# A change to a kernel

A Trainium2 kernel in Tile for eight cores. Each change is traced through the code before it is run; then its result is given, and at the end why.

## The reference

~~~python
import math
import jax
import jax.numpy as jnp
from jax import lax
import numpy as np
D_MODEL = 2048
BATCH = 1
SEQ = 256
DEPTH = 2
N_MIXERS = 2
N_ATTN_LAYERS = (DEPTH + 1) // 2
N_CONV_LAYERS = DEPTH // 2
HEAD_DIM = 128
N_HEADS = D_MODEL // HEAD_DIM
N_KV_HEADS = 4
N_REP = N_HEADS // N_KV_HEADS
IDX_HEADS = 16
IDX_DIM = 64
TOPK_MAX = 256
Q_BLOCK = 128
CONV_WIDTH = 3
FFN_HIDDEN = int(math.ceil(8 * D_MODEL / 3 / 256) * 256)
ROPE_THETA = 10000.0
RMS_EPS = 1e-6
Q_COLS = N_HEADS * HEAD_DIM
KV_COLS = N_KV_HEADS * HEAD_DIM
QI_COLS = IDX_HEADS * IDX_DIM
ATTN_IN_COLS = Q_COLS + 2 * KV_COLS + QI_COLS + IDX_DIM + IDX_HEADS
ATTN_SPLITS = (Q_COLS, Q_COLS + KV_COLS, Q_COLS + 2 * KV_COLS,
               Q_COLS + 2 * KV_COLS + QI_COLS, Q_COLS + 2 * KV_COLS + QI_COLS + IDX_DIM)
kernel_name = "hybrid_dsa_shortconv_swiglu"
def _rmsnorm(x, g):
    xf = x.astype(jnp.float32)
    y = xf * lax.rsqrt(jnp.mean(xf * xf, axis=-1, keepdims=True) + RMS_EPS)
    return (y * g.astype(jnp.float32)).astype(x.dtype)
def _rope_tables(seq_len, dim):
    inv_freq = 1.0 / (ROPE_THETA ** (jnp.arange(0, dim, 2, dtype=jnp.float32) / dim))
    ang = jnp.arange(seq_len, dtype=jnp.float32)[:, None] * inv_freq[None, :]
    return jnp.cos(ang)[None, :, None, :], jnp.sin(ang)[None, :, None, :]
def _rope(x, cos, sin):
    xf = x.astype(jnp.float32)
    x1, x2 = jnp.split(xf, 2, axis=-1)
    out = jnp.concatenate([x1 * cos - x2 * sin, x2 * cos + x1 * sin], axis=-1)
    return out.astype(x.dtype)
def _dsa_mixer(h, w_in, q_norm, k_norm, w_out):
    B, S, _ = h.shape
    proj = h @ w_in
    q, k, v, qi, ki, wi = jnp.split(proj, ATTN_SPLITS, axis=-1)
    q = q.reshape(B, S, N_HEADS, HEAD_DIM)
    k = k.reshape(B, S, N_KV_HEADS, HEAD_DIM)
    v = v.reshape(B, S, N_KV_HEADS, HEAD_DIM)
    qi = qi.reshape(B, S, IDX_HEADS, IDX_DIM)
    ki = ki.reshape(B, S, 1, IDX_DIM)
    cos_h, sin_h = _rope_tables(S, HEAD_DIM)
    cos_i, sin_i = _rope_tables(S, IDX_DIM)
    q = _rope(_rmsnorm(q, q_norm), cos_h, sin_h)
    k = _rope(_rmsnorm(k, k_norm), cos_h, sin_h)
    qi = _rope(qi, cos_i, sin_i)
    ki = _rope(ki, cos_i, sin_i)[:, :, 0, :]
    wi = wi * (IDX_HEADS ** -0.5 * IDX_DIM ** -0.5)
    topk = min(TOPK_MAX, S // 4)
    key_pos = jnp.arange(S)
    batch_idx = jnp.arange(B)[:, None, None]
    scale = HEAD_DIM ** -0.5
    def block(qb):
        start = qb * Q_BLOCK
        tq = start + jnp.arange(Q_BLOCK)
        qi_b = lax.dynamic_slice_in_dim(qi, start, Q_BLOCK, axis=1)
        wi_b = lax.dynamic_slice_in_dim(wi, start, Q_BLOCK, axis=1)
        q_b = lax.dynamic_slice_in_dim(q, start, Q_BLOCK, axis=1)
        rel = jax.nn.relu(jnp.einsum('bqhd,bsd->bqhs', qi_b, ki).astype(jnp.float32))
        idx_score = jnp.einsum('bqhs,bqh->bqs', rel, wi_b.astype(jnp.float32))
        causal = key_pos[None, None, :] <= tq[None, :, None]
        idx_score = jnp.where(causal, idx_score, -jnp.inf)
        _, sel = lax.top_k(idx_score, topk)
        k_sel = k[batch_idx, sel]
        v_sel = v[batch_idx, sel]
        q_g = q_b.reshape(B, Q_BLOCK, N_KV_HEADS, N_REP, HEAD_DIM)
        logits = jnp.einsum('bqgrd,bqkgd->bqgrk', q_g, k_sel).astype(jnp.float32) * scale
        valid = (sel <= tq[None, :, None])[:, :, None, None, :]
        p = jax.nn.softmax(jnp.where(valid, logits, -jnp.inf), axis=-1).astype(v.dtype)
        o = jnp.einsum('bqgrk,bqkgd->bqgrd', p, v_sel)
        return o.reshape(B, Q_BLOCK, N_HEADS * HEAD_DIM)
    o = lax.map(block, jnp.arange(S // Q_BLOCK))
    o = jnp.transpose(o, (1, 0, 2, 3)).reshape(B, S, N_HEADS * HEAD_DIM)
    return o @ w_out
def _shortconv_mixer(h, w_in, conv_w, w_out):
    proj = h @ w_in
    b_gate, c_gate, u = jnp.split(proj, 3, axis=-1)
    z = c_gate * u
    zp = jnp.pad(z, ((0, 0), (CONV_WIDTH - 1, 0), (0, 0)))
    y = conv_w[0] * zp[:, :-2] + conv_w[1] * zp[:, 1:-1] + conv_w[2] * zp[:, 2:]
    return (b_gate * y) @ w_out
def _swiglu(h, w_gate, w_up, w_down):
    return (jax.nn.silu(h @ w_gate) * (h @ w_up)) @ w_down
def setup_float32(seed: int = 0) -> dict:
    key = jax.random.key(0)
    ks = jax.random.split(key, 16)
    f32 = jnp.float32
    def w(k, shape, fan_in):
        return jax.random.normal(k, shape, f32) * (fan_in ** -0.5)
    def gain(k, shape):
        return 1.0 + 0.02 * jax.random.normal(k, shape, f32)
    na, nc = N_ATTN_LAYERS, N_CONV_LAYERS
    return {
        "x": jax.random.normal(ks[0], (BATCH, SEQ, D_MODEL), f32),
        "attn_norm": gain(ks[1], (na, D_MODEL)),
        "attn_w_in": w(ks[2], (na, D_MODEL, ATTN_IN_COLS), D_MODEL),
        "attn_q_norm": gain(ks[3], (na, HEAD_DIM)),
        "attn_k_norm": gain(ks[4], (na, HEAD_DIM)),
        "attn_w_out": w(ks[5], (na, N_HEADS * HEAD_DIM, D_MODEL), N_HEADS * HEAD_DIM),
        "conv_norm": gain(ks[6], (nc, D_MODEL)),
        "conv_w_in": w(ks[7], (nc, D_MODEL, 3 * D_MODEL), D_MODEL),
        "conv_w": w(ks[8], (nc, CONV_WIDTH, D_MODEL), CONV_WIDTH),
        "conv_w_out": w(ks[9], (nc, D_MODEL, D_MODEL), D_MODEL),
        "ffn_norm": gain(ks[10], (DEPTH, D_MODEL)),
        "ffn_w_gate": w(ks[11], (DEPTH, D_MODEL, FFN_HIDDEN), D_MODEL),
        "ffn_w_up": w(ks[12], (DEPTH, D_MODEL, FFN_HIDDEN), D_MODEL),
        "ffn_w_down": w(ks[13], (DEPTH, FFN_HIDDEN, D_MODEL), FFN_HIDDEN),
    }
def reference_float32(x, attn_norm, attn_w_in, attn_q_norm, attn_k_norm, attn_w_out,
              conv_norm, conv_w_in, conv_w, conv_w_out,
              ffn_norm, ffn_w_gate, ffn_w_up, ffn_w_down):
    for i in range(DEPTH):
        j = i // N_MIXERS
        if i % N_MIXERS == 0:
            x = x + _dsa_mixer(_rmsnorm(x, attn_norm[j]), attn_w_in[j], attn_q_norm[j],
                               attn_k_norm[j], attn_w_out[j])
        else:
            x = x + _shortconv_mixer(_rmsnorm(x, conv_norm[j]), conv_w_in[j], conv_w[j], conv_w_out[j])
        x = x + _swiglu(_rmsnorm(x, ffn_norm[i]), ffn_w_gate[i], ffn_w_up[i], ffn_w_down[i])
    return x
_drawn_inputs = setup_float32
def setup_float32(seed=0):
    import zlib
    import numpy as np
    out = dict(_drawn_inputs(seed))
    spreads = {}
    factors = {'attn_q_norm': 8.0, 'attn_k_norm': 8.0, 'conv_norm': 2.828, 'ffn_norm': 3.277}
    for name, (base, spread) in spreads.items():
        noise = np.random.default_rng([zlib.crc32(name.encode()), seed]).standard_normal(out[name].shape)
        drawn = base * np.exp(spread * noise) if base else spread * noise
        out[name] = jnp.asarray(drawn.astype(out[name].dtype))
    for name, factor in factors.items():
        out[name] = (out[name] * factor).astype(out[name].dtype)
    return out
def setup_inputs():
    return {k: jnp.asarray(v).astype(jnp.bfloat16) for k, v in setup_float32(0).items()}
def reference(**inputs):
    out = reference_float32(**{k: v.astype(jnp.float32) for k, v in inputs.items()})
    return jax.tree.map(lambda v: v.astype(jnp.bfloat16), out)
~~~

## The kernel

This version passes the check below.

~~~python
import numpy as np
import concourse.bass as bass
from concourse import mybir
BF = mybir.dt.bfloat16
F32 = mybir.dt.float32
ACT = mybir.ActivationFunctionType
OP = mybir.AluOpType
AX = mybir.AxisListType
G8 = [list(range(8))]
ALL = ("core_a", "core_b", "hbm")
NEG = -1.0e30
EPS = 1e-6
def input_shard_spec():
    return {
        "attn_w_out": (None, None, ALL),
        "conv_w": (None, None, ALL),
        "conv_norm": (None, ALL),
        "conv_w_out": (None, None, ALL),
        "ffn_norm": (None, ALL),
        "ffn_w_gate": (None, None, ALL),
        "ffn_w_up": (None, None, ALL),
        "ffn_w_down": (None, None, ALL),
    }
def _tables():
    def cs(dim):
        inv = 1.0 / (np.float32(10000.0) ** (np.arange(0, dim, 2, dtype=np.float32) / np.float32(dim)))
        ang = np.arange(256, dtype=np.float32)[:, None] * inv[None, :].astype(np.float32)
        return np.cos(ang).astype(np.float32), np.sin(ang).astype(np.float32)
    ch, sh = cs(128)
    ci, si = cs(64)
    tab = np.concatenate([ch, sh, ci, -si, si], axis=1)
    return np.ascontiguousarray(tab.reshape(2, 128, 224).transpose(1, 0, 2)).astype(np.float32)
def kernel(tc, ins, outs):
    nc = tc.nc
    out = outs[0]
    sync = mybir.DependencyInfo(mybir.DependencyClass.Sync, mybir.DependencyReason.DATA)
    pid = nc.sync.partition_id()
    grp = pid // 2
    wdmas = []
    ncoll = [0]
    def coll(outs_, ins_, pattern, kind, inc=16, **kw):
        ncoll[0] += 1
        with tc.collective(replica_groups=G8, shared_outs=[outs_], sems=1, stream=f"c{ncoll[0] % 12}") as cc:
            cc.remote_dma_broadcast_einops(outs_, ins_, remote_sem=cc.sems[0], **{kind: pattern}, **kw)
            cc.wait_inc(cc.sems[0], inc, acquire=[outs_])
    def wload(dst, src, depth=3, slow=False):
        d = nc.sync.dma_start(out=dst, in_=src, allow_slow_non_contiguous=True) if slow else \
            nc.sync.dma_start(out=dst, in_=src)
        if len(wdmas) >= depth:
            tc.add_manual_dep(d.ins, wdmas[-depth].ins.name, sync, reason="throttle")
        wdmas.append(d)
        return d
    with (
        tc.sbuf_pool(name="const", bufs=1) as cp,
        tc.sbuf_pool(name="wts", bufs=1) as wp,
        tc.sbuf_pool(name="act", bufs=1) as ap,
        tc.psum_pool(name="psum", bufs=1) as pp,
        tc.manual_schedule(engines={mybir.EngineType.PE, mybir.EngineType.Activation, mybir.EngineType.DVE}),
    ):
        def ps(tag, bufs, dtype=F32, name=None):
            n = 512 if dtype == F32 else 1024
            return pp.tile([128, n], dtype, tag=tag, bufs=bufs, name=name or tag)
        tab_d = nc.inline_tensor(_tables(), name="ropetab")
        wsel_d = nc.inline_tensor(np.ascontiguousarray(np.broadcast_to(np.eye(16, dtype=np.float32), (128, 16, 16))),
                                  name="headpick")
        idn_d = nc.inline_tensor(np.eye(128, dtype=np.float32), name="identity")
        fill = cp.tile([128, 512], BF, name="fill")
        nc.vector.memset(fill[:], 0.0)
        gains = cp.tile([28, 128], BF, name="gains")
        nc.scalar.dma_start(out=gains[0:16, :], in_=ins["attn_norm"][0].rearrange("(k p) -> k p", p=128))
        ident_b = cp.tile([128, 128], BF, name="ident_b")
        ident_f = cp.tile([128, 128], F32, name="ident_f")
        nc.scalar.dma_start(out=ident_f[:], in_=idn_d[:])
        ones_f = cp.tile([128, 128], F32, name="ones_f")
        nc.vector.memset(ones_f[:], 1.0)
        pfill = pp.tile([128, 512], F32, name="pfill")
        def keep_warm(n, after=None):
            for _ in range(n):
                i = nc.tensor.matmul(pfill[:], lhsT=fill[:, 0:128], rhs=fill[:], start=True, stop=True)
                if after is not None:
                    tc.add_manual_dep(i.ins, after.ins.name, sync, reason="pace")
        keep_warm(8)
        caus_b = cp.tile([128, 128], BF, name="caus_b")
        nc.gpsimd.memset(caus_b[:], 0.0)
        nc.gpsimd.affine_select(out=caus_b[:], in_=caus_b[:], pattern=[[-1, 128]], compare_op=OP.is_ge,
                                fill=NEG, base=0, channel_multiplier=1)
        nc.vector.tensor_copy(ident_b[:], ident_f[:])
        mhalf = cp.tile([128, 3], F32, name="mhalf")
        nc.vector.memset(mhalf[:], -0.5)
        warm = cp.tile([128, 4], F32, name="warm")
        nc.scalar.activation(warm[:, 0:3], mhalf[:], ACT.Exp)
        wsend = cp.tile([128, 2], BF, name="wsend")
        nc.vector.memset(wsend[:], 0.0)
        wrecv = cp.tile([128, 8, 2], BF, name="wrecv")
        coll(wrecv[:], wsend[:], "R p f -> S p R f", "repeat")
        gT = cp.tile([128, 28], F32, name="gT")
        agf = gT[:, 0:16]
        fg = gT[:, 16:20].rearrange("p (l j) -> p l j", l=2)
        cg = gT[:, 20:22]
        cwf = gT[:, 22:28].rearrange("p (w j) -> p w j", w=3)
        m_t = [cp.tile([128, 6, 128], BF, name=f"m{t}") for t in range(2)]
        wo = wp.tile([128, 16, 256], BF, name="wo")
        def gu_tiles(layer, cs=range(8)):
            return ([wp.tile([128, 2, 768], BF, tag="gua", bufs=8, name=f"gua{layer}_{c}") for c in cs],
                    [wp.tile([128, 2, 704], BF, tag="gub", bufs=8, name=f"gub{layer}_{c}") for c in cs])
        def dn_tiles(layer):
            return ([wp.tile([128, 5, 256], BF, tag="dn", bufs=8, name=f"dn{layer}_{r}") for r in range(8)],
                    wp.tile([128, 4, 256], BF, tag="dnx", bufs=1, name=f"dnx{layer}"))
        def load_gu(layer, tiles):
            for half, a, b, u in ((0, 0, 384, 384), (1, 384, 704, 384)):
                for c in range(8):
                    for o, w in ((0, "ffn_w_gate"), (u, "ffn_w_up")):
                        wload(tiles[half][c][:, :, o:o + b - a],
                              ins[w][layer, c * 256:(c + 1) * 256, a:b].rearrange("(k p) f -> p k f", p=128), 4)
        def load_dn(layer, tiles):
            full, rest = tiles
            w = ins["ffn_w_down"][layer]
            for r in range(8):
                d = nc.sync.dma_start(out=rest[16 * r:16 * r + 16],
                                      in_=w[r * 704 + 640:(r + 1) * 704, :].rearrange("(j p) f -> p j f", p=16))
                if r == 0:
                    tc.add_manual_dep(d.ins, wdmas[-4].ins.name, sync, reason="throttle")
            for r in range(8):
                wload(full[r][:], w[r * 704:r * 704 + 640, :].rearrange("(i p) f -> p i f", p=128), 2 + layer)
        xres = ap.tile([128, 2, 256], F32, name="xres")
        def newton_rsqrt(v, n, tagp, pool):
            I32 = mybir.dt.int32
            k = 0.703952253
            y = pool.tile([128, n], F32, tag=tagp + "y", bufs=2, name="nry")
            a = pool.tile([128, n], F32, tag=tagp + "a", bufs=2, name="nra")
            hv = pool.tile([128, n], F32, tag=tagp + "h", bufs=2, name="nrh")
            nc.vector.tensor_scalar(y[:].bitcast(I32), v.bitcast(I32), 1, None, OP.logical_shift_right)
            nc.vector.tensor_scalar(y[:].bitcast(I32), y[:].bitcast(I32), -1.0, float(0x5F1FFFF9), OP.mult, OP.add)
            nc.vector.tensor_scalar(hv[:], v, 0.5 * k * k, None, OP.mult)
            for w, c in ((v, 2.38924456), (hv[:], 1.5)):
                nc.vector.scalar_tensor_tensor(a[:], y[:], y[:, 0:1], w, OP.mult, OP.mult)
                nc.vector.scalar_tensor_tensor(y[:], a[:], c, y[:], OP.subtract, OP.mult)
            return y, k
        def proj_out(w, src, t, mid=None):
            p = ps("mm", 2)
            for j in range(2):
                for kt in range(16):
                    nc.tensor.matmul(p[:, j * 128:(j + 1) * 128], lhsT=w[:, kt, j * 128:(j + 1) * 128],
                                     rhs=src[:, kt // 2, (kt % 2) * 128:(kt % 2) * 128 + 128],
                                     start=(kt == 0), stop=(kt == 15))
                if j == 0 and mid:
                    mid()
            xr = xres[:, :, t * 128:(t + 1) * 128]
            nc.vector.tensor_tensor(xr, p[:, 0:256].rearrange("p (j f) -> p j f", j=2), xr, OP.add)
        def xpre(gain, t):
            xr = xres[:, :, t * 128:(t + 1) * 128]
            msg = ap.tile([128, 258], BF, tag="msg", bufs=2, name="msg")
            sq = ap.tile([128, 2, 128], F32, tag="sq", bufs=1, name="sq")
            nc.scalar.activation(sq[:], xr, ACT.Square)
            for j in range(2):
                nc.vector.tensor_scalar(msg[:, j * 128:(j + 1) * 128], xr[:, j], gain[:, j:j + 1], None, OP.mult)
            return msg, sq
        def xgo(msg, sq):
            p = ps("tp", 2)
            for j in range(2):
                nc.tensor.matmul(p[:, 0:1], lhsT=sq[:, j], rhs=ones_f[:, 0:1], start=(j == 0), stop=(j == 1))
            nc.vector.tensor_copy(msg[:, 256:257], p[:, 0:1])
            nc.vector.tensor_tensor(msg[:, 257:258], p[:, 0:1], msg[:, 256:257], OP.subtract)
            ev = ap.tile([128, 8, 258], BF, tag="xg", bufs=2, name="xg")
            coll(ev[:], msg[:], "R p f -> S p R f", "repeat")
            return ev
        def xstat(ev):
            ss = ap.tile([128, 1], F32, tag="ss", bufs=2, name="ss")
            nc.vector.tensor_reduce(ss[:], ev[:, :, 256:258], AX.XY, OP.add)
            nc.vector.tensor_scalar(ss[:], ss[:], 1.0 / 2048, EPS, OP.mult, OP.add)
            ry, c = newton_rsqrt(ss[:], 1, "nc", ap)
            dg = ap.tile([128, 128], F32, tag="dg", bufs=2, name="dg")
            nc.vector.tensor_scalar(dg[:], ident_f[:], ry[:, 0:1], c, OP.mult, OP.mult)
            return dg
        def xbc(dg):
            pb = ps("tp", 2)
            nc.tensor.matmul(pb[:, 0:128], lhsT=ones_f[:], rhs=dg[:], start=True, stop=True)
            rsb = ap.tile([128, 128], F32, tag="rsb", bufs=2, name="rsb")
            nc.vector.tensor_copy(rsb[:], pb[:, 0:128])
            return rsb
        def mmk(p, w_of, ev):
            for kt in range(16):
                nc.tensor.matmul(p, lhsT=w_of(kt), rhs=ev[:, kt // 2, (kt % 2) * 128:(kt % 2) * 128 + 128],
                                 start=(kt == 0), stop=(kt == 15))
        def hid_mm(gu, ev, i, mid=None):
            p = ps("acc", 3)
            half, c0 = (0, i * 128) if i < 3 else (1, (i - 3) * 128)
            if i < 5:
                for j in range(2):
                    mmk(p[:, j * 128:(j + 1) * 128],
                        lambda kt: gu[half][kt // 2][:, kt % 2, j * 384 + c0:j * 384 + c0 + 128], ev)
                    if j == 0 and mid:
                        mid()
            else:
                mmk(p[:, 0:128], lambda kt: gu[1][kt // 2][:, kt % 2, 256:384], ev)
            return p
        def hid_act(p, rsb, m, i):
            gs = ap.tile([128, 2, 128], F32, tag="gs", bufs=3, name="gs")
            sl = ap.tile([128, 128], F32, tag="sl", bufs=2, name="sl")
            if i < 5:
                rb = rsb[:].unsqueeze(1).broadcast_to([128, 2, 128])
                nc.vector.tensor_tensor(gs[:], p[:, 0:256].rearrange("p (j f) -> p j f", j=2), rb, OP.mult)
                nc.scalar.activation(sl[:], gs[:, 0], ACT.Silu)
                nc.vector.tensor_tensor(m[:, i], sl[:], gs[:, 1], OP.mult)
            else:
                nc.vector.tensor_tensor(gs[:, 0], p[:, 0:128], rsb[:], OP.mult)
                nc.scalar.activation(sl[64:128], gs[0:64, 0], ACT.Silu)
                nc.vector.tensor_tensor(m[64:128, 5], sl[64:128], gs[64:128, 0], OP.mult)
        def tail_cols(gu):
            for c in range(8):
                nc.vector.tensor_copy(gu[1][c][:, :, 320:384], gu[1][c][:, :, 640:704])
        def hid_head(gu, ev, m, dg):
            rsb = []
            h0 = hid_mm(gu, ev, 0)
            h1 = hid_mm(gu, ev, 1, lambda: rsb.append(xbc(dg)))
            hid_act(h0, rsb[0], m, 0)
            hid_act(h1, rsb[0], m, 1)
            return rsb[0]
        oT = [None, None]
        e = [None, None]
        with tc.sbuf_pool(name="attn", bufs=1) as tp:
            xt = [tp.tile([128, 2048], BF, name=f"xt{t}") for t in range(2)]
            xhi = tp.tile([128, 16, 256], BF, name="xhi")
            xlo = tp.tile([128, 16, 256], BF, name="xlo")
            widx = tp.tile([128, 16, 208], BF, name="widx")
            wqkv = tp.tile([128, 16, 512], BF, name="wqkv")
            wi_r = ins["attn_w_in"][0].rearrange("(k p) c -> p k c", p=128)
            for h in range(2):
                for t in range(2):
                    nc.sync.dma_start(out=xt[t][:, h * 1024:(h + 1) * 1024],
                                      in_=ins["x"][0, t * 128:(t + 1) * 128, h * 1024:(h + 1) * 1024])
                kk = slice(8 * h, 8 * h + 8)
                wload(widx[:, kk, 0:128], wi_r[:, kk, bass.ds(pid * 128 + 3072, 128)], 4)
                wload(widx[:, kk, 128:208], wi_r[:, kk, 4096:4176], 4)
            wsel = tp.tile([128, 2, 16], F32, name="wsel")
            wload(wsel[:], wsel_d[:, bass.ds(pid * 2, 2)], 6)
            tabi = tp.tile([128, 2, 96], F32, name="tabi")
            wload(tabi[:], tab_d[:, :, 128:224], 6)
            tabh = tp.tile([128, 2, 128], F32, name="tabh")
            wload(tabh[:], tab_d[:, :, 0:128], 6)
            qkn = tp.tile([128, 2, 128], BF, name="qkn")
            wload(qkn[:, 0], ins["attn_q_norm"][0:1, :].broadcast_to([128, 128]), 6)
            wload(qkn[:, 1], ins["attn_k_norm"][0:1, :].broadcast_to([128, 128]), 6)
            wv_loads = []
            for h in range(4):
                kk = slice(4 * h, 4 * h + 4)
                wload(wqkv[:, kk, 0:256], wi_r[:, kk, bass.ds(pid * 256, 256)], 4)
                wload(wqkv[:, kk, 256:384], wi_r[:, kk, bass.ds(grp * 128 + 2048, 128)], 4)
            for h in range(4):
                kk = slice(4 * h, 4 * h + 4)
                wv_loads.append(wload(wqkv[:, kk, 384:512], wi_r[:, kk, bass.ds(grp * 128 + 2560, 128)], 4))
            xsh = tp.tile([128, 2, 256], BF, name="xsh")
            wload(xsh[:], ins["x"][0][:, bass.ds(pid * 256, 256)].rearrange("(t p) f -> p t f", p=128), 4)
            nc.sync.dma_start(out=gains[16:20, :], in_=ins["ffn_norm"].rearrange("l (j p) -> (l j) p", p=128))
            nc.sync.dma_start(out=gains[20:22, :], in_=ins["conv_norm"][0].rearrange("(j p) -> j p", p=128))
            nc.sync.dma_start(out=gains[22:28, :], in_=ins["conv_w"][0].rearrange("w (j p) -> (w j) p", p=128))
            for h in range(4):
                wload(wo[:, 4 * h:4 * h + 4],
                      ins["attn_w_out"][0, h * 512:(h + 1) * 512].rearrange("(k p) f -> p k f", p=128), 4)
            gu0 = gu_tiles(0)
            dn0 = dn_tiles(0)
            load_gu(0, gu0)
            load_dn(0, dn0)
            causal = tp.tile([128, 2, 256], F32, name="causal")
            nc.gpsimd.memset(causal[:], 0.0)
            for t in range(2):
                nc.gpsimd.affine_select(out=causal[:, t], in_=causal[:, t], pattern=[[-1, 256]], compare_op=OP.is_ge,
                                        fill=NEG, base=t * 128, channel_multiplier=1)
            sel = tp.tile([128, 16], F32, name="sel")
            nc.vector.tensor_reduce(sel[:], ident_f[:].rearrange("q (r p) -> q p r", p=16), AX.X, OP.add)
            pg = ps("acc", 3, BF)
            nc.tensor.transpose(pg[:, 0:16], gains[0:16, :], ident_b[0:16, 0:16])
            nc.vector.tensor_copy(gT[:, 0:16], pg[:, 0:16])
            pidx = [ps("acc", 3, name=f"pidx{t}") for t in range(2)]
            ms = tp.tile([128, 2], F32, name="ms")
            rs = tp.tile([128, 2], F32, name="rs")
            msn = tp.tile([128, 2], F32, name="msn")
            emsn = tp.tile([128, 2], F32, name="emsn")
            rsk = tp.tile([16, 2, 128], F32, name="rsk")
            pows = []
            def stats(t):
                nc.scalar.activation(xt[t][:], xt[t][:], ACT.Square, accum_out=ms[:, t:t + 1])
                nc.vector.tensor_scalar(msn[:, t:t + 1], ms[:, t:t + 1], 1.0 / 2048, EPS, OP.mult, OP.add)
                pows.append(nc.gpsimd.tensor_tensor(rs[:, t:t + 1], msn[:, t:t + 1], mhalf[:, 0:1], OP.pow))
            def stats_diag(t):
                nc.vector.tensor_scalar(emsn[:, t:t + 1], msn[:, t:t + 1], EPS, None, OP.mult)
                dg = ap.tile([128, 128], F32, tag="dg", bufs=2, name="dg")
                nc.vector.tensor_scalar(dg[:], ident_f[:], rs[:, t:t + 1], None, OP.mult)
                return dg
            def stats_row(t, dg):
                pb = ps("tp", 2)
                nc.tensor.matmul(pb[0:16, 0:128], lhsT=ones_f[:, 0:16], rhs=dg[:], start=True, stop=True)
                nc.scalar.copy(rsk[:, t], pb[0:16, 0:128])
            def idx_mm(c, ts=(0, 1)):
                for kt in range(2 * c, 2 * c + 2):
                    for t in ts:
                        for i, xs in enumerate((xhi, xlo)):
                            nc.tensor.matmul(pidx[t][:, 0:208], lhsT=xs[:, kt, t * 128:(t + 1) * 128], rhs=widx[:, kt],
                                             start=(kt == 0 and i == 0), stop=(kt == 15 and i == 1))
            def split_t(c):
                p = ps(("tp", "mm")[c % 2], 2, BF)
                pv = p[:, 0:512].rearrange("p (k t f) -> p k t f", k=2, t=2)
                for k in range(2):
                    kt = c * 2 + k
                    for t in range(2):
                        nc.tensor.transpose(pv[:, k, t], xt[t][:, kt * 128:(kt + 1) * 128], ident_b[:])
                for k in range(2):
                    kt = c * 2 + k
                    nc.scalar.activation(xhi[:, kt], p[:, k * 256:(k + 1) * 256], ACT.Copy, scale=agf[:, kt:kt + 1])
                for k in range(2):
                    kt = c * 2 + k
                    nc.vector.scalar_tensor_tensor(xlo[:, kt], p[:, k * 256:(k + 1) * 256], agf[:, kt:kt + 1], xhi[:, kt],
                                                   OP.mult, OP.subtract)
            for c in range(4):
                split_t(c)
            keep_warm(4)
            idx_mm(0)
            idx_mm(1)
            for c in range(4, 8):
                split_t(c)
            for c in range(2, 6):
                idx_mm(c)
            for t in range(2):
                idx_mm(6, (t,))
                idx_mm(7, (t,))
            qiT = tp.tile([128, 256], F32, name="qiT")
            kiT = tp.tile([128, 256], F32, name="kiT")
            pqkv = [ps("acc", 3, name=f"pqkv{t}") for t in range(2)]
            qT = tp.tile([128, 2, 256], F32, name="qT")
            kT = tp.tile([128, 256], F32, name="kT")
            vv = tp.tile([128, 2, 128], BF, name="vv")
            wio, sc, rl, sca = [], [], [], []
            for t in range(2):
                n = 128 * (t + 1)
                wio.append(tp.tile([128, 2], F32, name=f"wio{t}"))
                sc.append(tp.tile([128, n], F32, name=f"sc{t}"))
                rl.append(tp.tile([128, 2, n], F32, name=f"rl{t}"))
                sca.append(tp.tile([128, n], F32, name=f"sca{t}"))
            def qk_mm(t, k0, k1):
                for kt in range(k0, k1):
                    for xs in (xhi, xlo):
                        nc.tensor.matmul(pqkv[t][:, 0:384], lhsT=xs[:, kt, t * 128:(t + 1) * 128], rhs=wqkv[:, kt, 0:384],
                                         start=(kt == 0 and xs is xhi), stop=(kt == 15 and xs is xlo))
            def v_mm(t):
                pv = ps("tp", 2)
                for kt in range(16):
                    nc.tensor.matmul(pv[:, 0:128], lhsT=xhi[:, kt, t * 128:(t + 1) * 128], rhs=wqkv[:, kt, 384:512],
                                     start=(kt == 0), stop=(kt == 15))
                nc.scalar.activation(vv[:, t], pv[:, 0:128], ACT.Copy, scale=rs[:, t:t + 1])
            def idx_rope(t):
                ri = tp.tile([128, 3, 64], F32, tag="ri", bufs=2, name="ri")
                r2 = tp.tile([128, 3, 64], F32, tag="r2", bufs=2, name="r2")
                pv = pidx[t][:, 0:192].rearrange("p (h f) -> p h f", h=3)
                cosb = tabi[:, t, 0:32].unsqueeze(1).broadcast_to([128, 6, 32])
                nc.vector.tensor_tensor(ri[:].rearrange("p h (a f) -> p (h a) f", a=2),
                                        pidx[t][:, 0:192].rearrange("p (h f) -> p h f", f=32), cosb, OP.mult)
                nsin = tabi[:, t, 32:64].unsqueeze(1).broadcast_to([128, 3, 32])
                psin = tabi[:, t, 64:96].unsqueeze(1).broadcast_to([128, 3, 32])
                nc.vector.tensor_tensor(r2[:, :, 0:32], pv[:, :, 32:64], nsin, OP.mult)
                nc.vector.tensor_tensor(r2[:, :, 32:64], pv[:, :, 0:32], psin, OP.mult)
                nc.vector.tensor_tensor(ri[:], ri[:], r2[:], OP.add)
                rk = tp.tile([128, 2, 64], F32, tag="rk", bufs=2, name="rk")
                nc.vector.tensor_copy(rk[:], ri[:, 2:3].broadcast_to([128, 2, 64]))
                wj = tp.tile([128, 2, 16], F32, tag="wj", bufs=2, name="wj")
                nc.vector.tensor_tensor(wj[:], pidx[t][:, 192:208].unsqueeze(1).broadcast_to([128, 2, 16]), wsel[:], OP.mult)
                nc.vector.tensor_reduce(wio[t][:], wj[:], AX.X, OP.add)
                return ri, rk
            def idx_tr(t, ri, rk):
                pt, pk = ps("mm", 2), ps("tp", 2)
                nc.tensor.transpose(pk[:, 0:128], rk[:].rearrange("p h f -> p (h f)"), ident_f[:])
                nc.tensor.transpose(pt[:, 0:128], ri[:, 0:2].rearrange("p h f -> p (h f)"), ident_f[:])
                nc.scalar.copy(kiT[:, t * 128:(t + 1) * 128], pk[:, 0:128])
                nc.scalar.copy(qiT[:, t * 128:(t + 1) * 128], pt[:, 0:128])
            def idx_scores(t):
                n = 128 * (t + 1)
                for h in range(2):
                    pscr = ps(("tp", "mm")[h], 2)
                    nc.tensor.matmul(pscr[:, 0:n], lhsT=qiT[64 * h:64 * h + 64, t * 128:(t + 1) * 128],
                                     rhs=kiT[64 * h:64 * h + 64, 0:n], start=True, stop=True)
                    nc.scalar.activation(rl[t][:, h], pscr[:, 0:n], ACT.Relu)
                nc.vector.scalar_tensor_tensor(sc[t][:], rl[t][:, 0], wio[t][:, 0:1], causal[:, t, 0:n], OP.mult, OP.add)
                i = nc.vector.scalar_tensor_tensor(sc[t][:], rl[t][:, 1], wio[t][:, 1:2], sc[t][:], OP.mult, OP.add)
                if t == 0:
                    tc.add_manual_dep(wv_loads[0].ins, i.ins.name, sync, reason="exchange first")
                coll(sca[t][:], sc[t][:], "R (S p) f -> S (R p) f", "rearrange")
            reds = [tp.tile([16, 128 * (t + 1)], F32, name=f"red{t}") for t in range(2)]
            def topk_mm(t):
                n = 128 * (t + 1)
                prs = ps("mm", 2)
                nc.tensor.matmul(prs[0:16, 0:n], lhsT=sel[:], rhs=sca[t][:], start=True, stop=True)
                return prs
            def topk_red(t, prs):
                n = 128 * (t + 1)
                nc.vector.tensor_tensor(reds[t][:], prs[0:16, 0:n], rsk[:, 0:t + 1].rearrange("p a f -> p (a f)"), OP.mult)
            def topk(t):
                n = 128 * (t + 1)
                red = reds[t]
                for r in range(8):
                    src = red[:]
                    m8 = tp.tile([16, 8], F32, tag="m8", bufs=2, name="m8")
                    nc.vector.max(m8[:], src)
                    mr = nc.vector.match_replace(red[:], m8[:], src, -3.0e38)
                    yield
                mloc = tp.tile([16, n], BF, name=f"mloc{t}")
                nc.vector.tensor_scalar(mloc[:], red[:], -2.0e38, NEG, OP.is_gt, OP.mult)
                mall = tp.tile([128, n], BF, name=f"mall{t}")
                coll(mall[:], mloc[:], "R p f -> S (R p) f", "repeat")
                masks[t] = mall
                yield
            masks = [None, None]
            plvs = [None, None]
            def rope(t):
                n = 128 * (t + 1)
                pq = pqkv[t]
                qss = tp.tile([128, 3], F32, tag="qss", bufs=2, name="qss")
                jq = tp.tile([128, 3, 128], F32, tag="jq", bufs=1, name="jq")
                for h in range(3):
                    nc.scalar.activation(jq[:, h], pq[:, h * 128:(h + 1) * 128], ACT.Square, accum_out=qss[:, h:h + 1])
                yield
                rstd = tp.tile([128, 3], F32, tag="rstd", bufs=2, name="rstd")
                nc.vector.tensor_scalar(qss[:], qss[:], 1.0 / 128, emsn[:, t:t + 1], OP.mult, OP.add)
                nc.gpsimd.tensor_tensor(rstd[:], qss[:], mhalf[:], OP.pow)
                rq = tp.tile([128, 3, 2, 64], F32, tag="rq", bufs=2, name="rq")
                r2 = tp.tile([128, 3, 2, 64], F32, tag="rq2", bufs=1, name="rq2")
                pv = pq[:, 0:384].rearrange("p (h a f) -> p h a f", h=3, a=2)
                nc.vector.tensor_tensor(rq[:], pv, gt[:, t, :, 0:2], OP.mult)
                yield
                nc.vector.tensor_tensor(r2[:, :, 0], pv[:, :, 1], gt[:, t, :, 2], OP.mult)
                nc.vector.tensor_tensor(r2[:, :, 1], pv[:, :, 0], gt[:, t, :, 3], OP.mult)
                yield
                nc.vector.tensor_tensor(rq[:], rq[:], r2[:], OP.add)
                rqs = tp.tile([128, 3, 128], F32, tag="rqs", bufs=2, name="rqs")
                for h in range(3):
                    nc.scalar.activation(rqs[:, h], rq[:, h].rearrange("p a f -> p (a f)"), ACT.Copy, scale=rstd[:, h:h + 1])
                yield
                pt = ps("mm", 2)
                for h in range(3):
                    nc.tensor.transpose(pt[:, h * 128:(h + 1) * 128], rqs[:, h], ident_f[:])
                nc.scalar.copy(kT[:, t * 128:(t + 1) * 128], pt[:, 256:384])
                nc.scalar.copy(qT[:, :, t * 128:(t + 1) * 128], pt[:, 0:256].rearrange("p (h f) -> p h f", h=2))
                yield
                pl = ps("acc", 3)
                plv = pl[:].rearrange("p (h f) -> p h f", h=2)
                for h in range(2):
                    nc.tensor.matmul(plv[:, h, 0:n], lhsT=qT[:, h, t * 128:(t + 1) * 128], rhs=kT[:, 0:n],
                                     start=(h == 0), stop=False, skip_group_check=True)
                    nc.tensor.matmul(plv[:, h, t * 128:n], lhsT=ident_b[:], rhs=caus_b[:], start=False, stop=False,
                                     skip_group_check=True)
                plvs[t] = plv
                yield
            def softmax(t):
                n = 128 * (t + 1)
                plv = plvs[t]
                for h in range(2):
                    nc.tensor.matmul(plv[:, h, 0:n], lhsT=ident_b[:], rhs=masks[t][:], start=False, stop=(h == 1),
                                     skip_group_check=True)
                nmx = tp.tile([128, 6], F32, tag="nmx", bufs=2, name="nmx")
                nc.vector.tensor_reduce(nmx[:, 0:2], plv[:, :, 0:n], AX.X, OP.max, negate=True)
                pe = tp.tile([128, 2, 256], BF, tag="pe", bufs=2, name="pe")
                for h in range(2):
                    nc.scalar.activation(pe[:, h, 0:n], plv[:, h, 0:n], ACT.Exp, bias=nmx[:, h:h + 1],
                                         accum_out=nmx[:, 2 + h:3 + h])
                yield
                nc.vector.reciprocal(nmx[:, 4:6], nmx[:, 2:4])
                pT = tp.tile([128, t + 1, 2, 128], BF, name=f"pT{t}")
                p = ps("tp", 2, BF)
                pb = tp.tile([128, 2, 256], BF, tag="pb", bufs=2, name="pb")
                for h in range(2):
                    nc.vector.tensor_scalar(pb[:, h, 0:n], pe[:, h, 0:n], nmx[:, 4 + h:5 + h], None, OP.mult)
                    for k in range(t + 1):
                        nc.tensor.transpose(p[:, (2 * k + h) * 128:(2 * k + h + 1) * 128], pb[:, h, k * 128:(k + 1) * 128],
                                            ident_b[:])
                nc.scalar.copy(pT[:].rearrange("p k h f -> p (k h f)"), p[:, 0:2 * n])
                yield
                po = ps("mm", 2)
                for k in range(t + 1):
                    nc.tensor.matmul(po[:, 0:256], lhsT=vv[:, k], rhs=pT[:, k].rearrange("p h f -> p (h f)"),
                                     start=(k == 0), stop=(k == t))
                om = ap.tile([128, 256], BF, tag="om", bufs=2, name="om")
                nc.scalar.copy(om[:], po[:, 0:256])
                ev = ap.tile([128, 8, 256], BF, tag="og", bufs=2, name="og")
                coll(ev[:], om[:], "R p f -> S p R f", "repeat")
                oT[t] = ev
                yield
            stats(0)
            qkx = tp.tile([128, 2, 2, 128], F32, name="qkx")
            for g, sg in ((0, 1.0), (1, -1.0)):
                for a, f in ((0, float(128 ** -0.5)), (1, 1.0)):
                    nc.scalar.activation(qkx[:, g, a], qkn[:, a], ACT.Copy, scale=sg * f)
            gt = tp.tile([128, 2, 3, 4, 64], F32, name="gt")
            def rope_tables(t):
                for h, a in ((0, 0), (1, 0), (2, 1)):
                    cos, sin = tabh[:, t, 0:64], tabh[:, t, 64:128]
                    nc.gpsimd.tensor_tensor(gt[:, t, h, 0:2], cos.unsqueeze(1).broadcast_to([128, 2, 64]),
                                            qkx[:, 0, a].rearrange("p (c f) -> p c f", c=2), OP.mult)
                    nc.gpsimd.tensor_tensor(gt[:, t, h, 2], sin, qkx[:, 1, a, 64:128], OP.mult)
                    nc.gpsimd.tensor_tensor(gt[:, t, h, 3], sin, qkx[:, 0, a, 0:64], OP.mult)
            rope_tables(0)
            keep_warm(2)
            rr0 = idx_rope(0)
            idx_tr(0, *rr0)
            rr1 = idx_rope(1)
            qk_mm(0, 0, 1)
            idx_scores(0)
            dg0 = stats_diag(0)
            qk_mm(0, 1, 2)
            idx_tr(1, *rr1)
            qk_mm(0, 2, 4)
            idx_scores(1)
            stats_row(0, dg0)
            stats(1)
            rope_tables(1)
            qk_mm(0, 4, 7)
            topk_red(0, topk_mm(0))
            k0, k1 = topk(0), topk(1)
            r0, r1 = rope(0), rope(1)
            s0, s1 = softmax(0), softmax(1)
            qk_mm(0, 7, 16)
            next(k0), next(k0), next(k0)
            dg1 = stats_diag(1)
            next(k0)
            next(r0)
            stats_row(1, dg1)
            prs1 = topk_mm(1)
            next(k0), next(k0)
            next(r0), next(k0), next(r0), next(k0), next(k0)
            v_mm(0)
            pg2 = ps("mm", 2, BF)
            nc.tensor.transpose(pg2[:, 0:28], gains[:, :], ident_b[0:28, 0:28])
            nc.scalar.copy(gT[:, 16:28], pg2[:, 16:28])
            for j in range(2):
                p = ps("tp", 2, BF)
                for t in range(2):
                    nc.tensor.transpose(p[:, t * 128:(t + 1) * 128], xsh[:, t, j * 128:(j + 1) * 128], ident_b[:])
                nc.scalar.copy(xres[:, j], p[:, 0:256])
            next(r0)
            topk_red(1, prs1)
            next(k1)
            qk_mm(1, 0, 6)
            next(r0)
            qk_mm(1, 6, 8)
            next(r0)
            next(k1)
            next(s0)
            next(k1)
            qk_mm(1, 8, 12)
            next(s0)
            qk_mm(1, 12, 13)
            next(s0)
            qk_mm(1, 13, 16)
            next(r1)
            next(k1), next(k1), next(k1), next(k1)
            next(r1), next(r1), next(r1)
            next(k1), next(k1)
            v_mm(1)
            keep_warm(5)
            proj_out(wo, oT[0], 0)
            xm = xpre(fg[:, 0], 0)
            next(r1)
            e[0] = xgo(*xm)
            next(r1)
            next(s1)
            keep_warm(4)
            h0 = hid_mm(gu0, e[0], 0, lambda: next(s1))
            dga = xstat(e[0])
            rsb = []
            next(s1)
            h1 = hid_mm(gu0, e[0], 1, lambda: rsb.append(xbc(dga)))
            rsba = rsb[0]
            hid_act(h0, rsba, m_t[0], 0)
            hid_act(h1, rsba, m_t[0], 1)
        with tc.sbuf_pool(name="tail", bufs=1, reuse_waits="tile") as qp:
            def send5(m):
                g = qp.tile([128, 4, 128], BF, tag="mg5", bufs=2, name="mg5")
                coll(g[:], m[64:128, 5], "R (j p) f -> S (R p) j f", "repeat", sizes={"j": 4})
                return g
            def sendm(m, a, b):
                g = qp.tile([128, 8, b - a, 128], BF, tag=f"mg{a}", bufs=2, name=f"mg{a}")
                coll(g[:], m[:, a:b], "R p i f -> S p R i f", "repeat")
                return g
            def ktiles(dn, g5, ga, gb):
                full, rest = dn
                for g, i0, n in ((ga, 0, 3), (None, 0, 0), (gb, 3, 2)):
                    if g is None:
                        for j in range(4):
                            yield rest[:, j], g5[:, j]
                    for i in range(n):
                        for r in range(8):
                            yield full[r][:, i0 + i], g[:, r, i]
            def down(dn, g, t):
                p = ps("mm", 2)
                for i, (w, h) in enumerate(ktiles(dn, *g)):
                    for j in range(2):
                        nc.tensor.matmul(p[:, j * 128:(j + 1) * 128], lhsT=w[:, j * 128:(j + 1) * 128], rhs=h,
                                         start=(i == 0 and j == 0), stop=(i == 43 and j == 1), skip_group_check=True)
                xr = xres[:, :, t * 128:(t + 1) * 128]
                nc.vector.tensor_tensor(xr, p[:, 0:256].rearrange("p (j f) -> p j f", j=2), xr, OP.add)
            def down_tok(dn, g, a, b):
                p = ps("mm", 2)
                for i, (w, h) in enumerate(ktiles(dn, *g)):
                    nc.tensor.matmul(p[:, 0:b - a], lhsT=h, rhs=w[:, a:b], start=(i == 0), stop=(i == 43))
                return p
            def hid(gu, ev, rsb, m, i):
                hid_act(hid_mm(gu, ev, i), rsb, m, i)
            ci = [qp.tile([128, 4, 3, 256], BF, name=f"ci{c}") for c in range(4)]
            ci_r = ins["conv_w_in"][0].rearrange("(k p) c -> p k c", p=128)
            for c in range(4):
                for j in range(3):
                    wload(ci[c][:, :, j], ci_r[:, 4 * c:4 * c + 4, bass.ds(pid * 256 + 2048 * j, 256)])
            co = qp.tile([128, 16, 256], BF, name="co")
            for h in range(2):
                wload(co[:, 8 * h:8 * h + 8],
                      ins["conv_w_out"][0, h * 1024:(h + 1) * 1024].rearrange("(k p) f -> p k f", p=128))
            gr = gu_tiles(1, range(4, 8))
            gu1 = ([qp.tile([128, 2, 768], BF, name=f"gua1_{c}") for c in range(4)] + gr[0],
                   [qp.tile([128, 2, 704], BF, name=f"gub1_{c}") for c in range(4)] + gr[1])
            load_gu(1, gu1)
            dn1 = dn_tiles(1)
            load_dn(1, dn1)
            z = qp.tile([128, 2, 258], F32, name="z")
            nc.gpsimd.memset(z[:, :, 0:2], 0.0)
            ma, mb = m_t
            hid(gu0, e[0], rsba, ma, 2)
            gaa = sendm(ma, 0, 3)
            tail_cols(gu0)
            proj_out(wo, oT[1], 1)
            x = xpre(fg[:, 0], 1)
            h = hid_mm(gu0, e[0], 3)
            e[1] = xgo(*x)
            hid_act(h, rsba, ma, 3)
            hid(gu0, e[0], rsba, ma, 5)
            g5a = send5(ma)
            h = hid_mm(gu0, e[0], 4)
            dgb = xstat(e[1])
            hid_act(h, rsba, ma, 4)
            gba = sendm(ma, 3, 5)
            rsbb = hid_head(gu0, e[1], mb, dgb)
            hid(gu0, e[1], rsbb, mb, 2)
            gab = sendm(mb, 0, 3)
            down(dn0, (g5a, gaa, gba), 0)
            x = xpre(cg, 0)
            h = hid_mm(gu0, e[1], 5)
            e[0] = xgo(*x)
            hid_act(h, rsbb, mb, 5)
            g5b = send5(mb)
            hid(gu0, e[1], rsbb, mb, 3)
            h = hid_mm(gu0, e[1], 4)
            dga = xstat(e[0])
            hid_act(h, rsbb, mb, 4)
            gbb = sendm(mb, 3, 5)
            bys = [None, None]
            def conv_cu(ev, t, j, mid=None):
                p = ps("acc", 3)
                for a in range(2):
                    mmk(p[:, a * 128:(a + 1) * 128],
                        lambda kt: ci[kt // 4][:, kt % 4, 1 + a, j * 128:(j + 1) * 128], ev)
                    if a == 0 and mid:
                        mid()
                return p
            def conv_z(p, rsb, t, j):
                rb = rsb[:].unsqueeze(1).broadcast_to([128, 2, 128])
                cu = ap.tile([128, 2, 128], F32, tag="gs", bufs=3, name="cu")
                nc.vector.tensor_tensor(cu[:], p[:, 0:256].rearrange("p (j f) -> p j f", j=2), rb, OP.mult)
                nc.vector.tensor_tensor(z[:, j, 2 + t * 128:2 + (t + 1) * 128], cu[:, 0], cu[:, 1], OP.mult)
            def conv_y(y, t, j):
                zz = z[:, j, t * 128:t * 128 + 130]
                nc.vector.tensor_scalar(y[:, j], zz[:, 0:128], cwf[:, 0, j:j + 1], None, OP.mult)
                nc.vector.scalar_tensor_tensor(y[:, j], zz[:, 1:129], cwf[:, 1, j:j + 1], y[:, j], OP.mult, OP.add)
                nc.vector.scalar_tensor_tensor(y[:, j], zz[:, 2:130], cwf[:, 2, j:j + 1], y[:, j], OP.mult, OP.add)
            def conv(ev, t, dg, late=False, mid=None):
                y = qp.tile([128, 2, 128], F32, tag="y", bufs=2, name="y")
                p0 = conv_cu(ev, t, 0)
                rs_ = []
                if not late:
                    rs_.append(xbc(dg))
                p1 = conv_cu(ev, t, 1, (lambda: rs_.append(xbc(dg))) if late else None)
                rsb = rs_[0]
                conv_z(p0, rsb, t, 0)
                conv_y(y, t, 0)
                conv_z(p1, rsb, t, 1)
                conv_y(y, t, 1)
                p = ps("acc", 3)
                for j in range(2):
                    mmk(p[:, j * 128:(j + 1) * 128], lambda kt: ci[kt // 4][:, kt % 4, 0, j * 128:(j + 1) * 128], ev)
                if mid:
                    mid()
                rb = rsb[:].unsqueeze(1).broadcast_to([128, 2, 128])
                bb = ap.tile([128, 2, 128], F32, tag="gs", bufs=3, name="bb")
                nc.vector.tensor_tensor(bb[:], p[:, 0:256].rearrange("p (j f) -> p j f", j=2), rb, OP.mult)
                by = ap.tile([128, 256], BF, tag="om", bufs=2, name="by")
                nc.vector.tensor_tensor(by[:].rearrange("p (j f) -> p j f", j=2), bb[:], y[:], OP.mult)
                bg = ap.tile([128, 8, 256], BF, tag="og", bufs=2, name="bg")
                coll(bg[:], by[:], "R p f -> S p R f", "repeat")
                return bg
            xtok = [None, None]
            def tok(t):
                p = ps("tp", 2)
                for j in range(2):
                    nc.tensor.transpose(p[:, j * 128:(j + 1) * 128], xres[:, j, t * 128:(t + 1) * 128], ident_f[:])
                xtok[t] = qp.tile([128, 256], F32, name=f"xk{t}")
                nc.scalar.copy(xtok[t][:], p[:, 0:256])
            bys[0] = conv(e[0], 0, dga)
            down(dn0, (g5b, gab, gbb), 1)
            x1 = xpre(cg, 1)
            def go1():
                e[1] = xgo(*x1)
            proj_out(co, bys[0], 0, go1)
            x = xpre(fg[:, 1], 0)
            keep_warm(3)
            e[0] = xgo(*x)
            dgb = xstat(e[1])
            dgs = []
            bys[1] = conv(e[1], 1, dgb, True, lambda: dgs.append(xstat(e[0])))
            dga = dgs[0]
            def store(p, t, a, b):
                fm = ap.tile([128, 256], BF, tag="om", bufs=2, name="fm")
                nc.vector.tensor_tensor(fm[:, a:b], p[:, 0:b - a], xtok[t][:, a:b], OP.add)
                fo = qp.tile([128, 8, b - a], BF, tag=f"fo{a}{b}", bufs=1, name="fo")
                coll(fo[:], fm[:, a:b], "R p f -> S p R f", "repeat")
                nc.scalar.dma_start(out=out[0, t * 128:(t + 1) * 128, :].rearrange("p (r f) -> p r f", r=8)[:, :, a:b],
                                    in_=fo[:])
            rsba = hid_head(gu1, e[0], ma, dga)
            hid(gu1, e[0], rsba, ma, 2)
            gaa = sendm(ma, 0, 3)
            proj_out(co, bys[1], 1)
            x = xpre(fg[:, 1], 1)
            tail_cols(gu1)
            h = hid_mm(gu1, e[0], 3)
            e[1] = xgo(*x)
            hid_act(h, rsba, ma, 3)
            hid(gu1, e[0], rsba, ma, 5)
            g5a = send5(ma)
            tok(0)
            tok(1)
            h = hid_mm(gu1, e[0], 4)
            dgb = xstat(e[1])
            hid_act(h, rsba, ma, 4)
            gba = sendm(ma, 3, 5)
            rsbb = hid_head(gu1, e[1], mb, dgb)
            hid(gu1, e[1], rsbb, mb, 2)
            gab = sendm(mb, 0, 3)
            hid(gu1, e[1], rsbb, mb, 5)
            g5b = send5(mb)
            hid(gu1, e[1], rsbb, mb, 3)
            hid(gu1, e[1], rsbb, mb, 4)
            gbb = sendm(mb, 3, 5)
            store(down_tok(dn1, (g5a, gaa, gba), 0, 256), 0, 0, 256)
            for a in (0, 128):
                store(down_tok(dn1, (g5b, gab, gbb), a, a + 128), 1, a, a + 128)
~~~

## The check

Each version is built for the chip and then run in the instruction-level simulator with its race detector on. The run must end, and the outputs must be finite and agree with the reference within bounds. A version can fail by a data race, a semaphore race, a deadlock, NaN or inf, wrong values, a read of memory that it has not written, or a refusal by the build. The simulator fills memory that was never written with NaN and refuses most reads of bytes that still belong to an earlier tile. Tile gives a tile its slot at its first write; tiles of one tag take their slots in the order in which the code first writes them, while other ready work may be reordered; a deadlock over slots is found when the kernel is built.

## Change 1, to the kernel above

~~~diff
--- before.py
+++ after.py
@@ -73,6 +73,8 @@
         nc.scalar.dma_start(out=ident_f[:], in_=idn_d[:])
         ones_f = cp.tile([128, 128], F32, name="ones_f")
         nc.vector.memset(ones_f[:], 1.0)
+        ones_b = cp.tile([128, 1], BF, name="ones_b")
+        nc.vector.memset(ones_b[:], 1.0)
         pfill = pp.tile([128, 512], F32, name="pfill")
         def keep_warm(n, after=None):
             for _ in range(n):
@@ -111,7 +113,7 @@
                 for c in range(8):
                     for o, w in ((0, "ffn_w_gate"), (u, "ffn_w_up")):
                         wload(tiles[half][c][:, :, o:o + b - a],
-                              ins[w][layer, c * 256:(c + 1) * 256, a:b].rearrange("(k p) f -> p k f", p=128), 4)
+                              ins[w][layer, c * 256:(c + 1) * 256, a:b].rearrange("(k p) f -> p k f", p=128), 3 if layer == 0 and half else 4)
         def load_dn(layer, tiles):
             full, rest = tiles
             w = ins["ffn_w_down"][layer]
@@ -150,7 +152,7 @@
         def xpre(gain, t):
             xr = xres[:, :, t * 128:(t + 1) * 128]
             msg = ap.tile([128, 258], BF, tag="msg", bufs=2, name="msg")
-            sq = ap.tile([128, 2, 128], F32, tag="sq", bufs=1, name="sq")
+            sq = ap.tile([128, 2, 128], BF, tag="sq", bufs=1, name="sq")
             nc.scalar.activation(sq[:], xr, ACT.Square)
             for j in range(2):
                 nc.vector.tensor_scalar(msg[:, j * 128:(j + 1) * 128], xr[:, j], gain[:, j:j + 1], None, OP.mult)
@@ -158,15 +160,14 @@
         def xgo(msg, sq):
             p = ps("tp", 2)
             for j in range(2):
-                nc.tensor.matmul(p[:, 0:1], lhsT=sq[:, j], rhs=ones_f[:, 0:1], start=(j == 0), stop=(j == 1))
-            nc.vector.tensor_copy(msg[:, 256:257], p[:, 0:1])
-            nc.vector.tensor_tensor(msg[:, 257:258], p[:, 0:1], msg[:, 256:257], OP.subtract)
+                nc.tensor.matmul(p[:, 0:1], lhsT=sq[:, j], rhs=ones_b[:], start=(j == 0), stop=(j == 1))
+            nc.vector.tensor_copy(msg[:, 256:258].bitcast(F32), p[:, 0:1])
             ev = ap.tile([128, 8, 258], BF, tag="xg", bufs=2, name="xg")
             coll(ev[:], msg[:], "R p f -> S p R f", "repeat")
             return ev
         def xstat(ev):
             ss = ap.tile([128, 1], F32, tag="ss", bufs=2, name="ss")
-            nc.vector.tensor_reduce(ss[:], ev[:, :, 256:258], AX.XY, OP.add)
+            nc.vector.tensor_reduce(ss[:], ev[:].bitcast(F32)[:, :, 128:129], AX.XY, OP.add)
             nc.vector.tensor_scalar(ss[:], ss[:], 1.0 / 2048, EPS, OP.mult, OP.add)
             ry, c = newton_rsqrt(ss[:], 1, "nc", ap)
             dg = ap.tile([128, 128], F32, tag="dg", bufs=2, name="dg")
~~~

### Trace

1. Hunks in order.
 (a) A new const tile `ones_b`, [128,1] bf16, with a VectorE memset to 1.0.
 (b) `load_gu`: the throttle depth becomes 3 for layer 0, half 1, and stays 4 elsewhere. It touches only manual edges among `nc.sync` DMAs.
 (c) `sq`, pool `act`, tag "sq", bufs=1, goes from F32 to bf16.
 (d) `xgo`: the rhs becomes `ones_b[:]`. The copy of a high part and the subtraction for a low part become one `tensor_copy` into `msg[:, 256:258].bitcast(F32)`. PSUM tag "tp" stays.
 (e) `xstat`: the reduce reads `ev[:].bitcast(F32)[:, :, 128:129]` in place of `ev[:, :, 256:258]`.

2. Who writes `ones_b` before its first read? `nc.vector.memset(ones_b[:], 1.0)` stands right after the `ones_f` memset, near the head of the VectorE stream. The first reader is the `xgo` matmul after `proj_out(wo, oT[0], 0)`. Tile tracks the RAW edge from VectorE to PE. The pool has bufs=1 and the name is unique, so nothing replaces the tile. Its size is two bytes per partition before padding, while `sq` falls from 1024 to 512 bytes per partition, so space does not tighten meaningfully. The value 1.0 is exact in bf16.

3. Is the matmul still legal? `lhsT=sq[:, j]` is [128,128] bf16 and `rhs=ones_b[:]` is [128,1] bf16, so the operand dtypes agree; a bf16 `sq` against the old fp32 `ones_f` would have mixed them. The output `p[:, 0:1]` is fp32 in one bank. j=0 has start=True and j=1 has stop=True, one group with no other group opened in that tile. `ones_f` keeps its other users: `stats_row` (`ones_f[:, 0:16]`) and `xbc` (`ones_f[:]`), both against the F32 `dg`. No F32 reader of `sq` remains, since `xgo` is the only reader.

4. Does bf16 `sq` cost too much accuracy? `nc.scalar.activation(sq[:], xr, ACT.Square)` computes in fp32 and rounds at the write, by at most about 2^-9 relative per element. The PE sums 256 such values per core into fp32, and eight cores give 2048. All terms are positive, so even wholly aligned rounding gives 0.2 % on the sum and 0.1 % on the rsqrt; roundings of mixed sign give far less. The activations are bf16 anyway. After the conv and FFN layers the top-k selection no longer follows: `xgo` is used only after attention, so no selection can flip. Accuracy is not a failure.

5. Alignment and shape of the sender's view. `msg` has a row of 258 bf16 = 516 bytes. Columns 256:258 are bytes 512..515. 512 is a multiple of 4, and the row is 129 fp32 words exactly, so the partition step converts to 129. Two bf16 elements become one fp32, shape [128,1], matching `p[:, 0:1]`. The Trainium skill's SBUF rule asks that an operand start at a multiple of its element size; this one does, given a tile base aligned as the padding implies. The source is one PSUM tensor read by VectorE, the output is SBUF.

6. Receiver's view. `ev` is [128,8,258] bf16, 4128 bytes per partition. Bitcast gives [128,8,129]; the slice 128:129 for r=0 is bytes 512..515, for r=3 it is 1548+512=2060..2063, for r=7 it is 3612+512=4124..4127, the last word. Each is exactly where the sender's word lands under `"R p f -> S p R f"`. All starts are multiples of 4. The reduce runs over [8,1] on `AX.XY` into `ss` [128,1] F32: eight per-core sums. Before, it added eight highs and eight lows; the total is the same quantity. Input and output are fp32, so no low-precision accumulation arises.

7. Is every byte of `msg` written before it is sent? `xpre` writes columns 0:128 and 128:256; the new copy covers 256:258 as one word. Dropping the separate write of column 257 therefore leaves no hole. The `coll` call reads `msg[:]` whole, so it depends on all three VectorE writes, provided overlaps go by tile bytes. `newton_rsqrt` already relies on tracked bitcast views (`y[:].bitcast(I32)`), though of equal size.

8. Can the bf16 view of a fp32 word do harm in transit? The low 16 bits of a sum are nearly arbitrary, so about one in 256 of the low halves has all eight bf16 exponent bits set and would read as NaN or inf in bf16. Does any arithmetic touch them as bf16? Matmuls use `ev[:, kt // 2, (kt % 2) * 128:...+128]`, columns 0..255 only. The reduce uses the fp32 view. The only bf16 access is the broadcast, from bf16 to bf16, hence a byte copy without cast. Whether the simulator tests DMA payloads for finiteness by dtype is not in the printed lines. This stays an open risk, not a shown fault.

9. Waits removed with the subtraction: it read `p` and `msg[:, 256:257]` on VectorE after the copy. With one instruction fewer, the "tp" slot is released after the copy alone, and the copy is the only remaining reader. The same-engine read-after-write between the two is gone too. `xg` and `msg` keep bufs=2 and the same order of first writes.

10. Throttle. `if len(wdmas) >= depth` holds long before `load_gu(0, ...)`. For half 1, c=0, the first load depends on `wdmas[-3]`, a DMA issued earlier on the same sync queue; the middle and last trips likewise point backwards. Two new loads plus the current one instead of three plus one stay in flight. An edge backwards adds no cycle here. The `gub` tag has eight slots and first writes remain in code order. `load_dn` still uses `wdmas[-4].ins`, which exists. Layer 1 has `3 if layer == 0 and half else 4` = 4, unchanged.

11. Weighing: no order, slot or bound is shown to break. The riskiest new access is the fp32 word carried inside a bf16 message; it closes with `ev[:].bitcast(F32)[:, :, 128:129]`, which reads the same bytes the sender wrote at 512..515, at offsets divisible by 4. The remaining doubt is a finiteness check on the bf16 broadcast, which would give E. The forecast is a pass.

Verdict before the run: it passes the check (chance of passing: 80 in 100).

### Result

The version produced NaN or inf.

~~~text
concourse.bass_interp.WorkerFailure: Worker process crashed during simulation: 7 (exit code 1), 8 (exit code 1)
Worker 7 raised bass_rust.NonfiniteError: msg_847 has 1 nan elements, 0.0030281007751937986%
(The other workers' errors are in this exception's `raised`, and on stderr.)
~~~

## Trying a fix

Step 8 left this open. The 1 NaN in `msg_847`, 0.00303 % of 128 x 258 elements, is likely the low half of the fp32 sum, since `coll` sends `msg[:]` as bf16. The send needs an fp32 view. No other message packs fp32 into bf16.

~~~diff
--- before.py
+++ after.py
@@ -164,5 +164,5 @@
             nc.vector.tensor_copy(msg[:, 256:258].bitcast(F32), p[:, 0:1])
             ev = ap.tile([128, 8, 258], BF, tag="xg", bufs=2, name="xg")
-            coll(ev[:], msg[:], "R p f -> S p R f", "repeat")
+            coll(ev[:].bitcast(F32), msg[:].bitcast(F32), "R p f -> S p R f", "repeat")
             return ev
         def xstat(ev):
~~~

Both sides become 129 fp32 words per row, with the same bytes and places. The last word is the finite sum. Each other word takes its exponent from a finite bf16 value, so it is finite too, and the matmuls still read every bf16 column as bf16. Increments and space stay as they were. The risk is a collective that refuses a bitcast destination or loses its dependencies, or a finiteness check by the tile's own dtype; both seem less likely than a pass. Chance of passing: 84 in 100.

The patched version passed the check.

The run confirms that typing the broadcast as fp32 is enough; the patched version was not run on a chip. None of the forecast's worries came true for this call: no refused bitcast, no reported race from lost dependencies, and no failure from a check by the tile's own dtype. The same bytes go out in the same order, so the patch only quiets the check. It gives up no part of the change. The throttle and bf16 `sq` were not tested alone.

## Why change 1 failed

The deciding rule, that data viewed as NaN stops the run, comes from the message. The message names the tile and not the access. The patch retypes only the broadcast call and the run then passes, so what raised is the read of `msg[:]` as bf16 in that broadcast. In bf16 terms a low half is NaN or inf when bits 7 to 14 of the fp32 word are all ones.

The original kernel sent two rounded bf16 numbers, both finite.

On a chip the bytes would arrive intact, so only the checker objects.

The trace in hindsight. Step 8 reached the place and then left it. It gave one in 256 and named the broadcast as the only bf16 access, but left open whether the simulator judges a payload by its dtype, and did not count the hits: "This stays an open risk, not a shown fault." The printed `xgo` calls, six of them with 128 rows, give 768 words per core and, if those bits are arbitrary, about three bad halves, so some hit was close to certain over eight cores. The statement of the check already lists "NaN or inf" as a failure, and `msg` is declared `BF`.

Step 11 then took `ev[:].bitcast(F32)[:, :, 128:129]` as closing the riskiest access, and forecast a pass although it still named a finiteness check on the broadcast as a doubt. That line covers only the receiver's arithmetic; the sender's `msg[:]` is still read as bf16.

Step 4 halves its bound: bf16 keeps eight significant bits, so rounding to nearest errs by up to about 2^-8, which gives 0.4 % on the sum and 0.2 % on the rsqrt at worst. The patched version keeps the bf16 `sq` and passes, so accuracy was still not the fault.

The layout and throttle numbers hold on recount: 516-byte rows, bytes 2060 and 4124, and two earlier loads plus the current one at depth 3.

To carry over. When a change stores raw fp32 words in a bf16 tile, list every access that still takes those bytes as bf16, copies and broadcasts included, and multiply the one-in-256 chance by the number of words sent.
